# A change to a kernel

A Trainium2 kernel in raw Bass. Each change is traced through the code before it is run; then its result is given, and at the end why.

## The inputs

From the reference program:

~~~python
D_MODEL = 1024
BATCH = 1
SEQ = 256
DEPTH = 2
CHUNK = 64
CONV_CH = 512
CONV_WIDTH = 3
GLA_HEADS = 4
GLA_DK = 64
GLA_DV = 128
GLA_KW = GLA_HEADS * GLA_DK
GLA_VW = GLA_HEADS * GLA_DV
GATE_RANK = 16
GATE_NORMALIZER = 16.0
GATE_LOG_MIN = -1.0
MIX_WIDTH = CONV_CH + GLA_VW
IN_WIDTH = 3 * CONV_CH + 2 * GLA_KW + 2 * GLA_VW + GATE_RANK
IN_SPLITS = (
    CONV_CH,
    2 * CONV_CH,
    3 * CONV_CH,
    3 * CONV_CH + GLA_KW,
    3 * CONV_CH + 2 * GLA_KW,
    3 * CONV_CH + 2 * GLA_KW + GLA_VW,
    3 * CONV_CH + 2 * GLA_KW + 2 * GLA_VW,
)
D_FF = 2816
N_EXPERTS = 8
TOP_K = 2
D_FF_EXPERT = 2816
N_DENSE = (DEPTH + 1) // 2
N_MOE = DEPTH // 2
DEEPNORM_ALPHA = (2.0 * DEPTH) ** 0.25
DEEPNORM_BETA = (8.0 * DEPTH) ** -0.25
LN_EPS = 1e-5
RMS_EPS = 1e-6
N_A = DEPTH // 2
N_B = DEPTH - N_A
PLE_DIM = 256
FOX_HEADS = 16
FOX_HEAD_DIM = D_MODEL // FOX_HEADS
FOX_IN = 3 * D_MODEL + FOX_HEADS
FOX_GATE_BIAS = 3.0
MLA_HEADS = 16
QK_NOPE_DIM = 128
BLOCK_Q = 128
def setup_inputs(seed=0):
    out = dict(first_inputs(seed))
    for name, value in second_inputs(seed + 1).items():
        if name != "x":
            out[name + "_2"] = value
    return out
def setup_inputs(seed=0):
    import zlib
    import numpy as np
    out = dict(_drawn_inputs(seed))
    spreads = {}
    factors = {'gk_b': 8.0,
     'gla_norm_w': 5.828,
     'ple_b_gate_2': 8.0,
     'fox_b_f_2': 44.576,
     'mla_q_norm_2': 8.0,
     'kv_norm_2': 8.0}
    for name, (base, spread) in spreads.items():
        noise = np.random.default_rng([zlib.crc32(name.encode()), seed]).standard_normal(out[name].shape)
        drawn = base * np.exp(spread * noise) if base else spread * noise
        out[name] = __import__('jax').numpy.asarray(drawn.astype(out[name].dtype))
    for name, factor in factors.items():
        out[name] = (out[name] * factor).astype(out[name].dtype)
    return out
~~~

## The kernel

This version passes the check below. Parts that the changes do not touch are left out, as marked.

~~~python
from contextlib import ExitStack
import numpy as np
# ... lines 3 to 8 stand in the diff
AX = mybir.AxisListType
P = 128
S = 256
T = S // P
D = 1024
KD = D // P
DEPTH = 2
# ... lines 16 to 30 left out
FF = 2816
FU = 256
NU = FF // FU
EXPERTS = 8
# ... lines 35 to 40 left out
NOPE = 128
ROPE = 64
VH = 128
QLORA = 384
# ... lines 45 to 54 stand in the diff
for _name, _w in (("ident", P), ("shift1", P), ("shift2", P), ("cross1", P), ("cross2", P), ("cum", P),
                  ("suffix", P), ("tri", P), ("ones", P), ("causal", P), ("chunks", 2), ("experts", EXPERTS),
                  ("cos", T * ROPE // 2), ("sin", T * ROPE // 2), ("minushalf", T * HEADS)):
# ... lines 58 to 79 left out
    half = ROPE // 2
# ... lines 81 to 86 left out
class Tally:
    DELTA = {
# ... lines 89 to 92 left out
        "tr16": dict(tg=8),
        "gla": dict(g=22, tg=4, w=7, act=8, dve=6, pool=2, acc=1, free=1, src=1),
# ... lines 95 to 137 stand in the diff
    plan = stages()
    tallies = [Tally()]
    for kind, _ in plan:
        tallies.append(tallies[-1].after(kind))
    steps = [(kind, arg, t, plan[max(i - 1, 0)][0]) for i, ((kind, arg), t) in enumerate(zip(plan, tallies))]
    with ExitStack() as ctx:
        def sb(name, cols, dt=F32, rows=P):
            return ctx.enter_context(nc.sbuf_tensor(name, [rows, cols], dt))
        def sem(name):
            return ctx.enter_context(nc.semaphore(name))
        G = ctx.enter_context(nc.psum_tensor("G", [P, 2, 512], F32))
        TB = ctx.enter_context(nc.psum_tensor("TB", [P, 2, 512], F32))
        A = ctx.enter_context(nc.psum_tensor("A", [P, 4, 512], F32))
        wide = [sb(f"wide{i}", WSLOT) for i in range(RW)]
        down = [sb(f"down{i}", DSLOT) for i in range(RD)]
        xs = sb("x_tok", T * D)
        x = xs[:, :].rearrange("p (t c) -> p t c", t=T)
        lnp = sb("ln_params", 2 * D)
        con = sb("con", NCONST)
# ... lines 157 to 167 stand in the diff
        ident, ones = C("ident"), C("ones")
        def area(at, *shape):
            size = 1
            for s in shape:
                size *= s
            v = arena[:, at:at + size]
            if len(shape) == 2:
                v = v.rearrange("p (a b) -> p a b", a=shape[0])
            if len(shape) == 3:
                v = v.rearrange("p (a b c) -> p a b c", a=shape[0], b=shape[1])
            return v
        uT = area(0, 16, S)
        src = area(4096, T, D)
# ... lines 181 to 189 left out
        mod = area(BIG, 6, D)
        proj = area(BIG + 6144, T, 3088)
        convw = area(BIG + 12320, WIDTH, CONV)
        gnw = area(BIG + 13856, DV)
        glowT = area(BIG + 13984, S)
# ... lines 195 to 202 stand in the diff
        qrT = area(BIG + 12288, MLA_H // 2, S)
        cq = area(BIG, T, QLORA)
# ... lines 205 to 226 left out
        hid = hbuf[:, :].rearrange("p (b t f) -> p b t f", b=2, t=T)
        hidT = hT[:, :].rearrange("p (b f s) -> p b f s", b=2, f=2)
        sgt = sg[:, :].rearrange("p (t f) -> p t f", t=T)
# ... lines 230 to 247 left out
        route = small[:, 200:216].rearrange("p (t e) -> p t e", t=T)
        rtmp = small[:, 216:232].rearrange("p (t e) -> p t e", t=T)
        condB = area(4096, KD, P)
        g_done = sem("g_done")
        g_read = sem("g_read")
        t_done = sem("t_done")
        t_evac = sem("t_evac")
        acc_done = sem("acc_done")
        acc_free = sem("acc_free")
        down_used = sem("down_used")
        act_ready = sem("act_ready")
# ... lines 259 to 262 left out
        act_step = sem("act_step")
        wide_full = [sem(f"wide_full{i}") for i in range(RW)]
        down_full = [sem(f"down_full{i}") for i in range(RD)]
        s_con = sem("con_loaded")
        s_x = sem("x_loaded")
        s_c = sem("c_loaded")
        s_rout = sem("router_loaded")
        s_ada = sem("ada_bias_loaded")
        s_gla = sem("gla_params_loaded")
        s_ln = sem("ln_params_loaded")
# ... lines 273 to 281 stand in the diff
            if arg == "dense":
                return I["ffn_w_gate"][0], I["ffn_w_up"][0], I["ffn_w_down"][0]
# ... lines 284 to 288 left out
        def _(sp):
            released = []
            state_w = {"w": 0}
            def wait_slot():
                w = state_w["w"]
                if w >= RW:
                    s, v = released[w - RW]
                    sp.wait_ge(s, v)
            def fill(view_k, kt, cols, freed_by):
                wait_slot()
                w = state_w["w"]
                dst = wide[w % RW][:, 0:kt * cols].rearrange("p (k c) -> p k c", k=kt)
                cut = (kt + 1) // 2
                for a, b in ((0, cut), (cut, kt)):
                    sp.dma_start(dst[:, a:b], view_k[:, a:b]).then_inc(wide_full[w % RW], 16)
                released.append(freed_by)
# ... lines 305 to 316 stand in the diff
                    v = kview(I["ada_w"][arg])
                    for c in range(12):
# ... lines 319 to 324 left out
                elif kind in ("out1", "out2"):
                    name, i = arg
                    w_ap = {"w_out": I["w_out"], "fox": I["fox_w_o_2"], "mla": I["mla_w_o_2"]}[name][i]
                    v, kt = kview(w_ap), (KD if kind == "out1" else 2 * KD)
                    cols = WSLOT // kt
                    for c in range(D // cols):
# ... lines 331 to 372 stand in the diff
                    v = kview(I["fox_w_in_2"][0])
                    for c in range(6):
# ... lines 375 to 377 left out
                elif kind == "mla":
                    fill(kview(I["mla_w_dq_2"][0]), KD, QLORA, (g_done, n.g + 2))
                    v = I["mla_w_uq_2"][0].rearrange("(k p) h d -> p k (h d)", p=P)
                    cols = 4 * (NOPE + ROPE)
# ... lines 382 to 395 left out
        def _(pe):
            def open_g(g):
                if not isinstance(g, int) or g >= 2:
                    pe.wait_ge(g_read, g - 1)
            def open_t(tg):
                if not isinstance(tg, int) or tg >= 2:
                    pe.wait_ge(t_evac, tg - 1)
# ... lines 403 to 406 left out
            def mm(o, lhsT, rhs, start, stop):
                return nc.tensor.matmul(o, lhsT, rhs, start=start, stop=stop, skip_group_check=True)
            def tok(t):
                return slice(t * P, (t + 1) * P)
            def project(g, t, aT, kt, rhs_of, cols):
                open_g(g)
                for k in range(kt):
                    last = mm(G[:, g % 2, 0:cols], aT[:, k, tok(t)], rhs_of(k), k == 0, k == kt - 1)
                return last.then_inc(g_done, 1)
# ... lines 416 to 425 left out
            def attention(n, g0, tg0, act0, heads, rows, scores_of, vcols, free0):
                todo = [(t, h) for t in range(T) for h in range(heads)]
                per_t = len(todo) // T
                for i in range(len(todo) + 2):
# ... lines 430 to 437 left out
                    if i >= 2:
                        t, h = todo[i - 2]
                        pe.wait_ge(t_evac, tg0 + i - 1)
                        if i == 2:
                            pe.wait_ge(acc_free, free0)
                        if vcols == VH and t and h == 0:
                            pe.wait_ge(acc_free, free0 + 1)
# ... lines 445 to 449 left out
                            v = fv
                        for b in range(t + 1):
# ... lines 452 to 505 stand in the diff
                    if arg == 0:
                        pe.wait_ge(dve_ready, 1)
                    else:
                        pe.wait_ge(cond_again, 1)
                    for c in range(12):
                        g = n.g + c
                        wide_ready(n.w + c)
                        open_g(g)
                        wv = slot(n.w + c, KD, 512)
# ... lines 515 to 523 stand in the diff
                elif kind == "gla":
                    pe.wait_ge(t_evac, n.tg)
                    for c in range(6):
                        wide_ready(n.w + c)
                        wv = slot(n.w + c, KD, 512)
# ... lines 529 to 605 left out
                elif kind in ("out1", "out2"):
                    pe.wait_ge(t_evac, n.tg)
                    pe.wait_ge(acc_free, n.free)
                    kt = KD if kind == "out1" else 2 * KD
                    cols = WSLOT // kt
                    for c in range(D // cols):
                        wide_ready(n.w + c)
                        wv = slot(n.w + c, kt, cols)
                        half, at = divmod(c * cols, 512)
                        for t in range(T):
                            for k in range(kt):
                                last = mm(A[:, 2 * t + half, at:at + cols], uT[:, k, tok(t)], wv[:, k, :],
                                          k == 0, k == kt - 1)
# ... lines 619 to 634 stand in the diff
                    wv = slot(n.w, KD, KVLORA + ROPE)
                    for t in range(T):
# ... lines 637 to 640 left out
                elif kind == "fox":
                    pe.wait_ge(t_evac, n.tg)
                    for c in range(4):
                        wide_ready(n.w + c)
                        wv = slot(n.w + c, KD, 512)
# ... lines 646 to 746 left out
        def _(act):
# ... lines 748 to 751 left out
            def link(ins):
                step[0] += 1
                ins.then_inc(act_step, 1)
                act.wait_ge(act_step, step[0])
# ... lines 756 to 763 left out
            def sum_squares(g, t, h, cols, junk, signal):
                ins = nc.scalar.activation(junk, G[:, g % 2, h * cols:(h + 1) * cols], ACT.Square,
                                           accum_out=ssq[:, t, h:h + 1])
                if signal:
                    ins.then_inc(act_ready, 1)
            def attention(n, g0, tg0, act0):
                for i in range(33):
                    if i < 32:
                        t, h = divmod(i, 16)
                        act.wait_ge(g_read, g0 + i + 1)
                        nc.scalar.activation(probs[:, i % 2, 0:P * (t + 1)], scores[:, i % 2, 0:P * (t + 1)], ACT.Exp,
                                             bias=nmax[:, i % 2:i % 2 + 1], accum_out=rsum[:, t, h:h + 1]) \
                            .then_inc(act_ready, 1)
# ... lines 777 to 805 stand in the diff
                elif kind == "gla":
                    evac(n.tg, glowT[0:RANK, :], S, RANK)
# ... lines 808 to 811 left out
                    for t in range(T):
                        g = n.g + 16 + t
                        act.wait_ge(g_done, g + 1)
                        nc.scalar.activation(e3[:, t, 0:2 * KW], G[:, g % 2, 0:2 * KW], ACT.Exp)
                        nc.scalar.activation(e3[:, t, 2 * KW:3 * KW], G[:, g % 2, 0:KW], ACT.Exp, scale=-1.0) \
                            .then_inc(act_ready, 1)
                    evac(n.tg + 2, gqT)
                    evac(n.tg + 3, gkT)
                    for t in range(T):
                        act.wait_ge(g_read, n.g + 16)
                        nc.scalar.activation(proj[:, t, C_H:C_H + VW], proj[:, t, C_G:C_G + VW], ACT.Silu) \
                            .then_inc(act_ready, 1)
                    for t in range(T):
                        g = n.g + 20 + t
                        act.wait_ge(g_done, g + 1)
# ... lines 827 to 835 stand in the diff
                elif kind == "kvdown":
                    for t in range(T):
                        act.wait_ge(g_done, n.g + t + 1)
# ... lines 839 to 861 left out
        def _(pool):
# ... lines 863 to 897 left out
            for kind, arg, n, _ in steps:
# ... lines 899 to 901 left out
                    root(n.dve, 1)
                elif kind == "ln":
# ... lines 904 to 918 stand in the diff
            V = nc.vector
            step = [0]
            def link(ins):
                step[0] += 1
                ins.then_inc(dve_step, 1)
                dve.wait_ge(dve_step, step[0])
            def copy_out(g, dst, cols, scale=None):
                dve.wait_ge(g_done, g + 1)
                if scale is None:
                    V.tensor_copy(flat(dst), G[:, g % 2, 0:cols]).then_inc(g_read, 1)
# ... lines 929 to 968 left out
            def weighted(n, t, fox):
                dve.wait_ge(acc_done, n.acc + (1 if fox or t == 0 else 2))
                dve.wait_ge(act_ready, n.act + 2 + 16 * (t + 1))
                if fox:
                    link(V.reciprocal(rinv[:, :, :], rsum[:, :, :]))
                    for b in range(4):
                        tt, half = divmod(b, 2)
# ... lines 976 to 979 left out
                    last.then_inc(acc_free, 1)
                    dve.wait_ge(acc_free, n.free + 1)
                else:
                    link(V.reciprocal(rinv[:, t, :], rsum[:, t, :]))
                    for b in range(4):
                        last = V.tensor_tensor(
                            src2[:, t, b * 512:(b + 1) * 512].rearrange("p (h d) -> p h d", h=4),
                            A[:, b, :].rearrange("p (h d) -> p h d", h=4),
# ... lines 988 to 1010 stand in the diff
                    dve.wait_ge(act_ready, 1)
                    V.tensor_copy(condB, condT.unsqueeze(2).to_broadcast([P, KD, P])).then_inc(dve_ready, 1)
                    dve.wait_ge(s_x, 16)
                elif kind == "ada":
                    if arg:
                        V.tensor_copy(condB, condT.unsqueeze(2).to_broadcast([P, KD, P])).then_inc(cond_again, 1)
                    dve.wait_ge(s_ada, 16 * (arg + 1))
                    for c in range(12):
                        g = n.g + c
                        dst = mod[:, c // 2, (c % 2) * 512:(c % 2 + 1) * 512]
# ... lines 1021 to 1029 left out
                elif kind == "gla":
# ... lines 1031 to 1087 left out
                    for t in range(T):
# ... lines 1089 to 1094 left out
                        last.then_inc(g_read, 1)
                        dve.wait_ge(g_read, g + 1)
                        last = V.tensor_tensor(y, y, proj[:, t, C_H:C_H + VW], ALU.mult)
# ... lines 1098 to 1109 stand in the diff
                            if how == "mod":
                                link(V.scalar_tensor_tensor(out=delta, in0=mod[:, which, :], scalar=1.0, in1=acc,
                                                            op0=ALU.add, op1=ALU.mult))
                            else:
                                dve.wait_ge(act_ready, n.act - 1 + t)
# ... lines 1115 to 1126 left out
                    V.tensor_copy(nmax[0:1, 0:1], mv[0:1, 0, 0:1]).then_inc(acc_free, 1)
                    dve.wait_ge(s_ln, 32 * (n.ln + 1))
                    for t in range(T):
# ... lines 1130 to 1133 left out
                        last = V.scalar_tensor_tensor(out=xt, in0=xt, scalar=rstd[:, t, 0:1], in1=lnp[:, D:2 * D],
                                                      op0=ALU.mult, op1=ALU.add)
# ... lines 1136 to 1144 stand in the diff
                    dve.wait_ge(g_read, n.g + 2)
                    for t in range(T):
# ... lines 1147 to 1151 left out
                    dve.wait_ge(act_ready, n.act + 1)
# ... lines 1153 to 1253 left out
~~~

## The check

Each version is built for the chip and then run in the instruction-level simulator with its race detector on. The run must end, and the outputs must be finite and agree with the reference within bounds. A version can fail by a data race, a semaphore race, a deadlock, NaN or inf, wrong values, a read of memory that it has not written, or a refusal by the build. The simulator fills memory that was never written with NaN and refuses most reads of bytes that still belong to an earlier tile.

## Change 1, to the kernel above

~~~diff
--- before.py
+++ after.py
@@ -3,6 +3,7 @@
 import concourse.bass as bass
 from concourse import mybir
 F32 = mybir.dt.float32
+F32R = mybir.dt.float32r
 U32 = mybir.dt.uint32
 ALU = mybir.AluOpType
 ACT = mybir.ActivationFunctionType
@@ -45,10 +46,11 @@
 KVLORA = 256
 THETA = 10000.0
 MASKED = -1e30
-RW = 4
+RW = 2
 RD = 2
 WSLOT = 4096
 DSLOT = 2048
+PAIR = 2 * NU
 NEED_WIDE = 32
 CONST_COLS = {}
 _col = 0
@@ -95,43 +97,43 @@
         "out1": dict(w=2, acc=2),
         "out2": dict(w=4, acc=4),
         "ln": dict(dve=2, pool=2, free=1, src=1, ln=1),
-        "ffn": dict(g=2 * NU, tg=NU, w=NU, d=NU, act=2 * NU),
-        "moe": dict(g=2 * NU * EXPERTS, tg=NU * EXPERTS, w=NU * EXPERTS, d=NU * EXPERTS, act=2 * NU * EXPERTS),
+        "trs8": dict(tg=4, act=4),
+        "ffn": dict(g=2 * NU, tg=NU, w=NU, d=NU, act=3 * NU, lo=6 * NU),
+        "moe": dict(g=2 * NU * EXPERTS, tg=NU * EXPERTS, w=NU * EXPERTS, d=NU * EXPERTS, act=3 * NU * EXPERTS,
+                    lo=6 * NU * EXPERTS, free=EXPERTS),
         "router": dict(g=2, act=1, dve=1),
         "kvdown": dict(g=2, tg=2, w=1, act=2, dve=3, pool=2),
         "fox": dict(g=24 + 32, tg=1 + 32, w=7, act=2 + 32, dve=2, acc=1, free=1, src=1),
         "mla": dict(g=2 + 24 + 24 + 32, tg=2 + 4 + 32, w=7, act=2 + 32, dve=3, pool=2, acc=2, free=2, src=1),
         "ple": dict(g=4, tg=1, w=3, act=2, acc=1),
     }
-    FIELDS = ("g", "tg", "w", "d", "act", "dve", "pool", "acc", "free", "src", "ln")
     def __init__(self):
         self.g = self.tg = self.w = self.d = self.act = self.dve = 0
-        self.pool = self.acc = self.free = self.src = self.ln = 0
+        self.pool = self.acc = self.free = self.src = self.ln = self.lo = 0
     def after(self, kind):
         new = Tally()
-        e = dict(self.DELTA[kind])
-        new.g, new.tg = self.g + e.pop("g", 0), self.tg + e.pop("tg", 0)
-        new.w, new.d = self.w + e.pop("w", 0), self.d + e.pop("d", 0)
-        new.act, new.dve = self.act + e.pop("act", 0), self.dve + e.pop("dve", 0)
-        new.pool, new.acc = self.pool + e.pop("pool", 0), self.acc + e.pop("acc", 0)
-        new.free, new.src = self.free + e.pop("free", 0), self.src + e.pop("src", 0)
-        new.ln = self.ln + e.pop("ln", 0)
+        e = self.DELTA[kind]
+        new.g, new.tg = self.g + e.get("g", 0), self.tg + e.get("tg", 0)
+        new.w, new.d = self.w + e.get("w", 0), self.d + e.get("d", 0)
+        new.act, new.dve = self.act + e.get("act", 0), self.dve + e.get("dve", 0)
+        new.pool, new.acc = self.pool + e.get("pool", 0), self.acc + e.get("acc", 0)
+        new.free, new.src = self.free + e.get("free", 0), self.src + e.get("src", 0)
+        new.ln, new.lo = self.ln + e.get("ln", 0), self.lo + e.get("lo", 0)
         return new
 def stages():
     plan = [("start", 0)]
     for l in range(DEPTH):
         plan += [("ada", l), ("mod", 0), ("tr8", "src"), ("gla", l), ("tr8", "src"), ("out1", ("w_out", l)),
-                 ("ln", ("mod", 2)), ("mod", 3), ("tr8", "src")]
+                 ("ln", ("mod", 2)), ("mod", 3), ("trs8", "src")]
         plan += [("ffn", "dense")] if l % 2 == 0 else [("router", 0), ("moe", 0)]
         plan += [("ln", ("mod", 5))]
     for i in range(DEPTH):
-        plan += [("tr8", "x")]
         if i:
-            plan += [("kvdown", 0)]
-        plan += [("ffn", ("ffn1", i)), ("ln", ("half", 0)), ("tr8", "x")]
+            plan += [("tr8", "x"), ("kvdown", 0)]
+        plan += [("trs8", "x"), ("ffn", ("ffn1", i)), ("ln", ("half", 0)), ("tr8", "x")]
         plan += [("mla", 0), ("tr16", "src"), ("out2", ("mla", 0))] if i else \
                 [("fox", 0), ("tr8", "src"), ("out1", ("fox", 0))]
-        plan += [("ln", ("plain", 0)), ("tr8", "x"), ("ffn", ("ffn2", i)), ("ln", ("half", 0)),
+        plan += [("ln", ("plain", 0)), ("trs8", "x"), ("ffn", ("ffn2", i)), ("ln", ("half", 0)),
                  ("tr8", "x"), ("ple", i), ("ln", ("gate", 0))]
     return plan
 def build(nc, I, out):
@@ -157,11 +159,23 @@
         sg = sb("silu_gate", T * FU)
         hbuf = sb("hidden", 2 * T * FU)
         hT = sb("hidden_T", 2 * 2 * S)
+        hT_at = nc.sbuf_base - 4 * 4 * S
         small = sb("small", 256)
         idx8 = sb("expert_idx", T * 8, U32)
         routw = sb("router_w", KD * EXPERTS)
         BIG = 2 * 4096
-        arena = sb("arena", BIG + 15360)
+        ARENA = BIG + 15360 + 768
+        arena = sb("arena", ARENA)
+        arena_at = nc.sbuf_base - 4 * ARENA
+        def split_tensor(name, cols, at):
+            return nc.alloc_sbuf_tensor_at(name, [P, cols], F32R, offset=at)
+        uh = split_tensor("u_hi", KD * S, arena_at)
+        ul = split_tensor("u_lo", KD * S, arena_at + 4 * 2048)
+        hth = split_tensor("hidden_hi", 2 * S, hT_at)
+        htl = split_tensor("hidden_lo", 2 * S, hT_at + 4 * 2 * S)
+        piece_at = [arena_at + 4 * (BIG + 1024 * j) for j in (0, 1, 2, 3, 4, 6, 7, 8, 9, 10, 11, 12)]
+        w_hi = [split_tensor(f"w_hi{j}", 1024, piece_at[2 * j]) for j in range(6)]
+        w_lo = [split_tensor(f"w_lo{j}", 1024, piece_at[2 * j + 1]) for j in range(6)]
         def C(name):
             a, b = CONST_COLS[name]
             return con[:, a:b]
@@ -195,8 +209,9 @@
         gkw2 = area(BIG + 14240, KW)
         gkb = area(BIG + 14496, KW)
         cqT = area(2048, 3, S)
-        ckvT = area(2816, 2, S)
-        krT = area(3328, S)
+        ckvT = area(BIG + 15360, 2, S)
+        krT = area(BIG + 15872, S)
+        moe_sum = area(BIG + 13312, T, D)
         qnT = area(BIG, MLA_H, S)
         knT = area(BIG + 4096, MLA_H, S)
         vtok = area(BIG + 8192, T, 2 * D)
@@ -273,9 +288,31 @@
         s_attn = sem("attn_params_loaded")
         s_ple = sem("ple_params_loaded")
         s_out = sem("out_stored")
+        hi_ready = sem("hi_ready")
+        lo_ready = sem("lo_ready")
+        up_used = sem("up_used")
+        down0_used = sem("down0_used")
         cond_again = sem("cond_again")
         def ring_count(base, n, depth, need):
             return base * (need // depth) + need * (n // depth + 1)
+        def up_pieces(c, j):
+            if isinstance(c, int) and c == 0:
+                return j + 1
+            return c * 6 + (j - 1)
+        def down_pieces(c, f, units):
+            if isinstance(c, int) and c == units - 1:
+                return 6 * units - 1 + f
+            return c * 6 + (9 + f)
+        def roll(eng, units, step):
+            step(0, 0)
+            step(1, 1)
+            with eng.Fori(0, (units - 3) // 2) as i:
+                for j in (2, 3):
+                    step(j, i * 2 + j)
+            step(units - 1, units - 1)
+        def straight(eng, units, step):
+            for c in range(units):
+                step(c, c)
         def flat(ap):
             return {2: lambda a: a, 3: lambda a: a.rearrange("p a b -> p (a b)")}[len(ap.shape)](ap)
         def swiglu(arg):
@@ -305,12 +342,13 @@
                 state_w["w"] = w + 1
             def kview(w_ap):
                 return w_ap.rearrange("(k p) c -> p k c", p=P)
-            def unit(slot, dslot, gate, up, dn, at):
+            def load_up(slot, gate, up, at):
                 gv = wide[slot][:, :].rearrange("p (k h f) -> p k h f", k=KD, h=2)
                 sp.dma_start(gv[:, :, 0], kview(gate)[:, :, bass.ds(at, FU)]).then_inc(wide_full[slot], 16)
                 sp.dma_start(gv[:, :, 1], kview(up)[:, :, bass.ds(at, FU)]).then_inc(wide_full[slot], 16)
-                return (down[dslot][:, :].rearrange("p (f c) -> p f c", f=2),
-                        dn[bass.ds(at, FU), :].rearrange("(f p) c -> p f c", p=P))
+            def load_down(dslot, dn, at):
+                sp.dma_start(down[dslot][:, :].rearrange("p (f c) -> p f c", f=2),
+                             dn[bass.ds(at, FU), :].rearrange("(f p) c -> p f c", p=P)).then_inc(down_full[dslot], 16)
             sp.dma_start(con[:, :], I["con"]).then_inc(s_con, 16)
             for kind, arg, n, _ in steps:
                 if kind == "ada":
@@ -331,42 +369,54 @@
                         fill(v[:, :, c * cols:(c + 1) * cols], kt, cols, (acc_done, n.acc + c + 1))
                 elif kind == "ffn":
                     gate, up, dn = swiglu(arg)
-                    def ffn_unit(j, c):
-                        dst, dsrc = unit((n.w + j) % RW, (n.d + j) % RD, gate, up, dn, c * FU)
-                        sp.wait_ge(down_used, n.d - RD + 1 + c) if n.d or j >= RD else None
-                        sp.dma_start(dst, dsrc).then_inc(down_full[(n.d + j) % RD], 16)
-                    peel = NU % RW
-                    for c in range(peel):
-                        wait_slot()
-                        ffn_unit(c, c)
-                        released.append((g_done, n.g + 2 * c + 2))
-                        state_w["w"] += 1
-                    wait_slot()
-                    with sp.Fori(0, NU // RW) as i:
-                        for j in range(RW):
-                            sp.wait_ge(g_done, i * (2 * RW) + (n.g + 2 * (peel + j - RW + 1)))
-                            ffn_unit(peel + j, i * RW + (peel + j))
-                    for c in range(peel, NU):
-                        released.append((g_done, n.g + 2 * c + 2))
-                    state_w["w"] += NU - peel
+                    def step_in(j, c):
+                        if j >= RW:
+                            sp.wait_ge(lo_ready, up_pieces(c - RW, 3) + n.lo)
+                        load_up((n.w + j) % RW, gate, up, c * FU)
+                        if j:
+                            down_in(j - 1, c - 1)
+                    def down_in(j, c):
+                        if j >= RD:
+                            sp.wait_ge(lo_ready, down_pieces(c - RD, 1, NU) + n.lo)
+                        elif n.lo:
+                            sp.wait_ge(lo_ready, n.lo)
+                        load_down((n.d + j) % RD, dn, c * FU)
+                    for c in range(3):
+                        if c < RW:
+                            wait_slot()
+                            state_w["w"] += 1
+                            released.append((lo_ready, n.lo + up_pieces(c, 3)))
+                        step_in(c, c)
+                    with sp.Fori(0, (NU - 3) // 2) as i:
+                        for j in (3, 4):
+                            step_in(j, i * 2 + j)
+                    down_in(NU - 1, NU - 1)
+                    for c in range(RW, NU):
+                        released.append((lo_ready, n.lo + up_pieces(c, 3)))
+                    state_w["w"] += NU - RW
                 elif kind == "moe":
                     gates, ups, dns = I["moe_w_gate"][0], I["moe_w_up"][0], I["moe_w_down"][0]
-                    def moe_unit(e, at, u):
-                        dst, dsrc = unit((n.w + e) % RW, (n.d + e) % RD, gates[e], ups[e], dns[e], at)
-                        sp.wait_ge(down_used, u + (n.d - RD + 1))
-                        sp.dma_start(dst, dsrc).then_inc(down_full[(n.d + e) % RD], 16)
-                    for e in range(EXPERTS):
+                    for _ in range(RW):
                         wait_slot()
-                        moe_unit(e, 0, e)
-                        released.append((g_done, n.g + 2 * e + 2))
                         state_w["w"] += 1
-                    with sp.Fori(1, NU) as i:
-                        for e in range(EXPERTS):
-                            sp.wait_ge(g_done, i * (2 * EXPERTS) + (n.g + 2 * (e - RW + 1)))
-                            moe_unit(e, i * FU, i * EXPERTS + e)
-                    for u in range(EXPERTS, NU * EXPERTS):
-                        released.append((g_done, n.g + 2 * u + 2))
-                    state_w["w"] += (NU - 1) * EXPERTS
+                        released.append(None)
+                    with sp.Fori(0, EXPERTS // 2) as i:
+                        lo0 = i * (6 * PAIR) + n.lo
+                        for c in range(PAIR):
+                            sp.wait_ge(lo_ready, lo0 + up_pieces(c - RW, 3) if c >= RW else lo0)
+                            gate = gates[bass.ds(i * 2 + c // NU, 1)].rearrange("e d f -> (e d) f")
+                            up = ups[bass.ds(i * 2 + c // NU, 1)].rearrange("e d f -> (e d) f")
+                            load_up((n.w + c) % RW, gate, up, (c % NU) * FU)
+                            for b in ([c - 1] if c else []) + ([c] if c == PAIR - 1 else []):
+                                if b >= RD:
+                                    sp.wait_ge(lo_ready, lo0 + down_pieces(b - RD, 1, PAIR))
+                                dn = dns[bass.ds(i * 2 + b // NU, 1)].rearrange("e d f -> (e d) f")
+                                load_down((n.d + b) % RD, dn, (b % NU) * FU)
+                    for c in range(RW, NU * EXPERTS):
+                        in_last = c - (EXPERTS // 2 - 1) * PAIR
+                        released.append((lo_ready, n.lo + (EXPERTS // 2 - 1) * 6 * PAIR + up_pieces(in_last, 3))
+                                        if in_last >= 0 else None)
+                    state_w["w"] += NU * EXPERTS - RW
                 elif kind == "kvdown":
                     fill(kview(I["kv_w_down_2"]), KD, KVLORA + ROPE, (g_done, n.g + 2))
                 elif kind == "fox":
@@ -452,54 +502,61 @@
                             last = mm(o, pbT[:, i % 2, b, :], v[:, b, h * vcols:(h + 1) * vcols], b == 0, b == t)
                         if (i - 2) % per_t == per_t - 1 and (vcols == VH or t == T - 1):
                             last.then_inc(acc_done, 1)
-            def up_half(g, w, t, sl):
-                open_g(g)
-                wv = wide[sl][:, :].rearrange("p (k c) -> p k c", k=KD)
-                for k in range(KD):
-                    last = mm(G[:, t, :], uT[:, k, tok(t)], wv[:, k, :], k == 0, k == KD - 1)
-                last.then_inc(g_done, 1)
-            def turn_hidden(tg, par, g_after):
-                pe.wait_ge(g_read, g_after)
-                open_t(tg)
-                for f in range(2):
-                    for t in range(T):
-                        last = nc.tensor.transpose(TB[:, par, f * S + t * P:f * S + (t + 1) * P],
-                                                   hid[:, par, t, tok(f)], ident)
-                last.then_inc(t_done, 1)
-            def down_half(tg, par, dsl, full, first, final):
-                pe.wait_ge(t_evac, tg + 1)
-                pe.wait_ge(down_full[dsl], full)
-                dv = down[dsl][:, :].rearrange("p (f c) -> p f c", f=2)
-                for t in range(T):
+            uhv = uh[:, :].rearrange("p (k s) -> p k s", k=KD)
+            ulv = ul[:, :].rearrange("p (k s) -> p k s", k=KD)
+            hthv = hth[:, :].rearrange("p (f s) -> p f s", f=2)
+            htlv = htl[:, :].rearrange("p (f s) -> p f s", f=2)
+            def mm3(o, a_hi, a_lo, b_hi, b_lo, start, stop):
+                mm(o, a_hi, b_hi, start, False)
+                mm(o, a_hi, b_lo, False, False)
+                return mm(o, a_lo, b_hi, False, stop)
+            def run(n, units, walk, past, first_of, last_of, fresh_acc):
+                def up(j, c):
+                    for q in range(4):
+                        pe.wait_ge(lo_ready, past * 6 + up_pieces(c, q) + n.lo)
+                        if q == 0:
+                            open_g((c + past) * 2 + (n.g + 1))
+                        hi = w_hi[q][:, :].rearrange("p (k c) -> p k c", k=2)
+                        lo = w_lo[q][:, :].rearrange("p (k c) -> p k c", k=2)
+                        for kk in range(2):
+                            k = 2 * q + kk
+                            for t in range(T):
+                                last = mm3(G[:, t, :], uhv[:, k, tok(t)], ulv[:, k, tok(t)], hi[:, kk, :], lo[:, kk, :],
+                                           k == 0, k == KD - 1)
+                                if k == KD - 1:
+                                    last.then_inc(g_done, 1)
+                        if q < 3:
+                            last.then_inc(up_used, 1)
+                def down_product(j, c):
+                    if j in first_of:
+                        pe.wait_ge(acc_free, fresh_acc(j))
                     for f in range(2):
-                        for half in range(2):
-                            last = mm(A[:, 2 * t + half, :], hidT[:, par, f, tok(t)],
-                                      dv[:, f, half * 512:(half + 1) * 512], first and f == 0, final and f == 1)
-                last.then_inc(down_used, 1)
-            def ffn(n, total, body, peel):
-                def up_and_down(j, c, first):
-                    wr = n.w + j
-                    base = (c - j)
-                    pe.wait_ge(wide_full[wr % RW], ring_count(base, wr, RW, NEED_WIDE))
-                    up_half(c * 2 + n.g, wr, 0, wr % RW)
-                    if not first:
-                        turn_hidden(c + (n.tg - 1), (n.tg + j - 1) % 2, c * 2 + n.g)
-                    up_half(c * 2 + (n.g + 1), wr, 1, wr % RW)
-                    if not first:
-                        down_at(j - 1, c - 1, isinstance(c, int) and c == 1, False)
-                def down_at(j, c, opening, final):
-                    d = n.d + j
-                    down_half(c + n.tg, (n.tg + j) % 2, d % RD, ring_count(c - j, d, RD, 16), opening, final)
-                assert n.g % 2 == 0
-                for c in range(peel):
-                    if c == 1:
-                        pe.wait_ge(acc_free, n.free)
-                    up_and_down(c, c, c == 0)
-                with pe.Fori(0, (total - peel) // body) as i:
-                    for j in range(body):
-                        up_and_down(peel + j, i * body + (peel + j), False)
-                turn_hidden(n.tg + total - 1, (n.tg + total - 1) % 2, n.g + 2 * total)
-                down_at(total - 1, total - 1, False, True)
+                        pe.wait_ge(lo_ready, past * 6 + down_pieces(c, f, units) + n.lo)
+                        hi, lo = w_hi[4 + f], w_lo[4 + f]
+                        for t in range(T):
+                            for half in range(2):
+                                cols = slice(half * 512, half * 512 + 512)
+                                last = mm3(A[:, 2 * t + half, :], hthv[:, f, tok(t)], htlv[:, f, tok(t)],
+                                           hi[:, cols], lo[:, cols], j in first_of and f == 0, j in last_of and f == 1)
+                        last.then_inc(down_used if f else down0_used, 1)
+                def turn(j, c):
+                    tg = (c + past) + n.tg
+                    pe.wait_ge(g_read, (c + past) * 2 + (n.g + 2))
+                    open_t(tg)
+                    for f in range(2):
+                        for t in range(T):
+                            last = nc.tensor.transpose(TB[:, (n.tg + j) % 2, f * S + t * P:f * S + (t + 1) * P],
+                                                       hid[:, 0, t, tok(f)], ident)
+                    last.then_inc(t_done, 1)
+                def step(j, c):
+                    up(j, c)
+                    if j:
+                        pe.wait_ge(t_evac, (c + past) + n.tg)
+                        down_product(j - 1, c - 1)
+                    turn(j, c)
+                walk(pe, units, step)
+                pe.wait_ge(t_evac, past + (n.tg + units))
+                down_product(units - 1, units - 1)
             pe.wait_ge(s_con, 16)
             for kind, arg, n, before in steps:
                 if kind == "ada":
@@ -515,9 +572,11 @@
                         for k in range(KD):
                             last = mm(G[:, g % 2, :], condB[:, k, :], wv[:, k, :], k == 0, k == KD - 1)
                         last.then_inc(g_done, 1)
-                elif kind in ("tr8", "tr16"):
+                elif kind in ("tr8", "tr16", "trs8"):
                     pe.wait_ge(src_ready, n.src)
-                    kt = int(kind[2:])
+                    if kind == "trs8":
+                        pe.wait_ge(t_evac, n.tg)
+                    kt = 16 if kind == "tr16" else 8
                     view = x if arg == "x" else (src if kt == 8 else src2)
                     for j in range(kt // 2):
                         transposes(n.tg + j, [view[:, t, tok(2 * j + k)] for k in range(2) for t in range(T)])
@@ -619,16 +678,24 @@
                         last.then_inc(acc_done, 1)
                 elif kind == "ffn":
                     pe.wait_ge(t_evac, n.tg)
-                    ffn(n, NU, RW, NU % RW)
+                    run(n, NU, roll, 0, (0,), (NU - 1,), lambda j: n.free)
                 elif kind == "moe":
                     pe.wait_ge(t_evac, n.tg)
-                    ffn(n, NU * EXPERTS, EXPERTS, EXPERTS)
+                    with pe.Fori(0, EXPERTS // 2) as i:
+                        run(n, PAIR, straight, i * PAIR, (0, NU), (NU - 1, PAIR - 1),
+                            lambda j: i * 2 + (n.free + j // NU))
                 elif kind == "router":
                     pe.wait_ge(t_evac, n.tg)
                     pe.wait_ge(s_rout, 16)
                     rv = routw[:, :].rearrange("p (k e) -> p k e", k=KD)
                     for t in range(T):
-                        project(n.g + t, t, uT, KD, lambda k: rv[:, k, :], EXPERTS)
+                        g = n.g + t
+                        open_g(g)
+                        for k in range(KD):
+                            mm(G[:, g % 2, 0:EXPERTS], uhv[:, k, tok(t)].bitcast(F32), rv[:, k, :], k == 0, False)
+                            last = mm(G[:, g % 2, 0:EXPERTS], ulv[:, k, tok(t)].bitcast(F32), rv[:, k, :],
+                                      False, k == KD - 1)
+                        last.then_inc(g_done, 1)
                 elif kind == "kvdown":
                     pe.wait_ge(t_evac, n.tg)
                     wide_ready(n.w)
@@ -777,29 +844,53 @@
                     if i >= 1:
                         t = (i - 1) // 16
                         evac(tg0 + i - 1, pbT[:, (i - 1) % 2, 0:t + 1, :], P * (t + 1))
-            def ffn(n, total, body, peel):
-                def silu(c2, t):
-                    act.wait_ge(g_done, c2 + (n.g + t + 1))
-                    nc.scalar.activation(sgt[:, t, :], G[:, t, 0:FU], ACT.Silu).then_inc(act_ready, 1)
-                def turn(c, par):
-                    act.wait_ge(t_done, c + (n.tg + 1))
-                    nc.scalar.activation(hidT[:, par].rearrange("p f s -> p (f s)"), TB[:, par, :], ACT.Copy) \
-                        .then_inc(t_evac, 1)
-                def unit(j, c, first):
-                    silu(c * 2, 0)
-                    if not first:
-                        turn(c - 1, (n.tg + j - 1) % 2)
-                    silu(c * 2, 1)
-                for c in range(peel):
-                    unit(c, c, c == 0)
-                with act.Fori(0, (total - peel) // body) as i:
-                    for j in range(body):
-                        unit(peel + j, i * body + (peel + j), False)
-                turn(total - 1, (n.tg + total - 1) % 2)
+            def run(n, units, walk, past):
+                def piece(j, c, q):
+                    if q < 4:
+                        w = n.w + j
+                        act.wait_ge(wide_full[w % RW], ring_count((c - j) + past, w, RW, NEED_WIDE))
+                        raw = wide[w % RW][:, q * 1024:(q + 1) * 1024]
+                        if q < 3:
+                            act.wait_ge(up_used, (c + past) * 3 + (3 * n.d - 2 + q)) if j or n.d else None
+                        else:
+                            act.wait_ge(g_done, (c + past) * 2 + n.g)
+                    else:
+                        d = n.d + j
+                        act.wait_ge(down_full[d % RD], ring_count((c - j) + past, d, RD, 16))
+                        raw = down[d % RD][:, (q - 4) * 1024:(q - 3) * 1024]
+                        if n.d or j:
+                            act.wait_ge(down_used if q == 5 else down0_used, (c + past) + n.d)
+                    nc.scalar.activation(w_hi[q][:, :], raw, ACT.Copy).then_inc(hi_ready, 1)
+                def step(j, c):
+                    if j == 0:
+                        piece(0, c, 0)
+                        piece(0, c, 1)
+                    piece(j, c, 2)
+                    piece(j, c, 3)
+                    if j:
+                        piece(j - 1, c - 1, 4)
+                        piece(j - 1, c - 1, 5)
+                    if j < units - 1:
+                        piece(j + 1, c + 1, 0)
+                        piece(j + 1, c + 1, 1)
+                    for t in range(T):
+                        act.wait_ge(g_done, (c + past) * 2 + (n.g + t + 1))
+                        nc.scalar.activation(sgt[:, t, :], G[:, t, 0:FU], ACT.Silu).then_inc(act_ready, 1)
+                    act.wait_ge(t_done, (c + past) + (n.tg + 1))
+                    nc.scalar.activation(hth[:, :], TB[:, (n.tg + j) % 2, :], ACT.Copy).then_inc(act_ready, 1)
+                walk(act, units, step)
+                piece(units - 1, units - 1, 4)
+                piece(units - 1, units - 1, 5)
             for kind, arg, n, before in steps:
                 if kind == "start":
                     act.wait_ge(s_c, 16)
                     nc.scalar.activation(condT, cT, ACT.Silu).then_inc(act_ready, 1)
+                elif kind == "trs8":
+                    for j in range(4):
+                        tg = n.tg + j
+                        act.wait_ge(t_done, tg + 1)
+                        nc.scalar.activation(uh[:, j * 512:(j + 1) * 512], TB[:, tg % 2, :], ACT.Copy) \
+                            .then_inc(act_ready, 1)
                 elif kind in ("tr8", "tr16"):
                     for j in range(int(kind[2:]) // 2):
                         evac(n.tg + j, uT[:, 2 * j:2 * j + 2, :])
@@ -827,9 +918,10 @@
                         for h in range(HEADS):
                             sum_squares(g, t, h, DV, hbuf[:, t * VW + h * DV:t * VW + (h + 1) * DV], h == HEADS - 1)
                 elif kind == "ffn":
-                    ffn(n, NU, RW, NU % RW)
+                    run(n, NU, roll, 0)
                 elif kind == "moe":
-                    ffn(n, NU * EXPERTS, EXPERTS, EXPERTS)
+                    with act.Fori(0, EXPERTS // 2) as i:
+                        run(n, PAIR, straight, i * PAIR)
                 elif kind == "router":
                     act.wait_ge(dve_ready, n.dve + 1)
                     nc.scalar.activation(e2, gap, ACT.Exp).then_inc(act_ready, 1)
@@ -904,15 +996,14 @@
                     root(n.dve, 1)
                     pool.wait_ge(src_ready, n.src + 1)
                     load_ln(n.ln + 1)
-                    if n.ln == 0:
+                    if n.ln == 1:
                         load_gla(1)
-                    if n.ln == 1:
                         load_ada(1)
                     if n.ln == 2 * DEPTH - 1:
                         pool.dma_start(qnw, bc(I["mla_q_norm_2"][0])).then_inc(s_attn, 16)
                         pool.dma_start(kvnw, bc(I["kv_norm_2"])).then_inc(s_attn, 16)
                         pool.dma_start(bfrow[0:1, :], I["fox_b_f_2"]).then_inc(s_attn, 16)
-                    if arg[0] == "plain":
+                    if n.ln >= 2 * DEPTH and n.ln % 4 == 2:
                         load_ple((n.ln - 2 * DEPTH) // 4)
         @block.vector
         def _(dve):
@@ -988,23 +1079,53 @@
                             rinv[:, t, b * 4:b * 4 + 4].unsqueeze(2).to_broadcast([P, 4, VH]), ALU.mult)
                     last.then_inc(acc_free, 1)
                     dve.wait_ge(acc_free, n.free + 1 + t)
-            def ffn(n, total, body, peel, weighted_units):
-                def unit(j, c):
-                    par = (n.tg + j) % 2
-                    for t in range(T):
-                        dve.wait_ge(act_ready, c * 2 + (n.act + t + 1))
-                        if weighted_units:
-                            ins = V.scalar_tensor_tensor(out=hid[:, par, t, :], in0=sgt[:, t, :],
-                                                         scalar=route[:, t, j % EXPERTS:j % EXPERTS + 1],
+            def run(n, units, walk, past, route_of, drain_after, drained):
+                def piece(j, c, q):
+                    if q < 4:
+                        raw = wide[(n.w + j) % RW][:, q * 1024:(q + 1) * 1024]
+                        count = up_pieces(c, q)
+                    else:
+                        raw = down[(n.d + j) % RD][:, (q - 4) * 1024:(q - 3) * 1024]
+                        count = down_pieces(c, q - 4, units)
+                    dve.wait_ge(hi_ready, past * 6 + count + n.lo)
+                    V.tensor_tensor(w_lo[q][:, :], raw, w_hi[q][:, :].bitcast(F32), ALU.subtract).then_inc(lo_ready, 1)
+                def step(j, c):
+                    if j == 0:
+                        piece(0, c, 0)
+                        piece(0, c, 1)
+                    piece(j, c, 2)
+                    piece(j, c, 3)
+                    if j:
+                        piece(j - 1, c - 1, 4)
+                        piece(j - 1, c - 1, 5)
+                    if j < units - 1:
+                        piece(j + 1, c + 1, 0)
+                        piece(j + 1, c + 1, 1)
+                    for t in range(T):
+                        dve.wait_ge(act_ready, (c + past) * 3 + (n.act + t + 1))
+                        if route_of:
+                            ins = V.scalar_tensor_tensor(out=hid[:, 0, t, :], in0=sgt[:, t, :], scalar=route_of(j, t),
                                                          in1=G[:, t, FU:2 * FU], op0=ALU.mult, op1=ALU.mult)
                         else:
-                            ins = V.tensor_tensor(hid[:, par, t, :], sgt[:, t, :], G[:, t, FU:2 * FU], ALU.mult)
+                            ins = V.tensor_tensor(hid[:, 0, t, :], sgt[:, t, :], G[:, t, FU:2 * FU], ALU.mult)
                         ins.then_inc(g_read, 1)
-                for c in range(peel):
-                    unit(c, c)
-                with dve.Fori(0, (total - peel) // body) as i:
-                    for j in range(body):
-                        unit(peel + j, i * body + (peel + j))
+                    dve.wait_ge(act_ready, (c + past) * 3 + (n.act + 3))
+                    V.tensor_tensor(htl[:, :], TB[:, (n.tg + j) % 2, :], hth[:, :].bitcast(F32), ALU.subtract) \
+                        .then_inc(t_evac, 1)
+                    if j - 1 in drain_after:
+                        drain(j - 1, c - 1)
+                def drain(j, c):
+                    dve.wait_ge(down_used, (c + past) + (n.d + 1))
+                    dve.wait_ge(acc_free, drained(j))
+                    for t in range(T):
+                        acc = A[:, 2 * t:2 * t + 2, :].rearrange("p h c -> p (h c)")
+                        last = V.tensor_tensor(moe_sum[:, t, :], moe_sum[:, t, :], acc, ALU.add)
+                    last.then_inc(acc_free, 1)
+                walk(dve, units, step)
+                piece(units - 1, units - 1, 4)
+                piece(units - 1, units - 1, 5)
+                if units - 1 in drain_after:
+                    drain(units - 1, units - 1)
             for kind, arg, n, before in steps:
                 if kind == "start":
                     dve.wait_ge(s_con, 16)
@@ -1098,12 +1219,16 @@
                     last.then_inc(src_ready, 1)
                 elif kind == "ln":
                     how, which = arg
-                    if before == "ffn" or before == "moe":
+                    if before == "moe":
+                        dve.wait_ge(acc_free, n.free)
+                    elif before == "ffn":
                         dve.wait_ge(down_used, n.d)
                     else:
                         dve.wait_ge(acc_done, n.acc)
                     for t in range(T):
                         acc = A[:, 2 * t:2 * t + 2, :].rearrange("p h c -> p (h c)")
+                        if before == "moe":
+                            acc = moe_sum[:, t, :]
                         xt = x[:, t, :]
                         if how in ("mod", "gate"):
                             delta = src[:, t, :]
@@ -1136,9 +1261,17 @@
                     last.then_inc(src_ready, 1)
                     dve.wait_ge(src_ready, n.src + 1)
                 elif kind == "ffn":
-                    ffn(n, NU, RW, NU % RW, False)
+                    run(n, NU, roll, 0, None, (), None)
                 elif kind == "moe":
-                    ffn(n, NU * EXPERTS, EXPERTS, EXPERTS, True)
+                    link(V.memset(moe_sum, 0.0))
+                    with dve.Fori(0, EXPERTS // 2) as i:
+                        run(n, PAIR, straight, i * PAIR, lambda j, t: route[:, t, bass.ds(i * 2 + j // NU, 1)],
+                            (NU - 1, PAIR - 1), lambda j: i * 2 + (n.free + j // NU))
+                elif kind == "trs8":
+                    for j in range(4):
+                        dve.wait_ge(act_ready, n.act + j + 1)
+                        V.tensor_tensor(ul[:, j * 512:(j + 1) * 512], TB[:, (n.tg + j) % 2, :],
+                                        uh[:, j * 512:(j + 1) * 512].bitcast(F32), ALU.subtract).then_inc(t_evac, 1)
                 elif kind == "router":
                     for t in range(T):
                         copy_out(n.g + t, logit[:, t, :], EXPERTS)
~~~

### Trace

1. Diff in order.
   - Constants: F32R; RW 4→2; PAIR=22.
   - Tally: `trs8` (tg 4, act 4), ffn/moe act 3 and lo 6 per unit, moe free=8. `stages()` gives trs8 before every ffn and router, and a separate tr8 before kvdown.
   - Memory: arena +768 columns; F32R overlays uh, ul, hth, htl and six w_hi/w_lo pairs; ckvT and krT move; moe_sum added.
   - New semaphores hi_ready, lo_ready, up_used, down0_used; helpers up_pieces, down_pieces, roll, straight.
   - SP: ffn and moe loads gated by lo_ready.
   - PE: three-product `run`, trs8, router on uh/ul.
   - ACT: hi pieces, silu, hth, uh. DVE: lo pieces, hid, htl, drain, ul, memset, ln source.
   - Pool: load_gla(1) and load_ple later.

2. Layout. hT is 1024 columns, 4096 bytes, and `4 * 4 * S` = 4096; both bases are taken straight after their allocation. uh is 0..2047, ul 2048..4095, and src starts at 4096. Pieces lie at BIG+1024j, skipping j=5, so BIG+5120..6143, which is mod[5], survives for `ln ("mod", 5)`. The last piece ends at BIG+13312, where moe_sum begins; it ends at 15360. ckvT is 15360..15871 and krT 15872..16127, the end of the arena. Wide shrinks by 32 KiB per partition against 3 KiB of growth, so space is no question.

3. Does a piece overwrite live data? mod[3] and mod[4] are read by the mod stage. ACT's first piece follows its own trs8 wait on t_done, and PE opened trs8 with `pe.wait_ge(src_ready, n.src)`. convw, gnw, gkw2, gkb overlap the last piece or moe_sum; `load_gla(1)` now runs at n.ln==1, after the dense ffn, behind `pool.wait_ge(src_ready, n.src + 1)`. load_ple fires at n.ln 6 and 10, giving indices 0 and 1, after ffn2 in both. qnw, kvnw and bfrow are still loaded at n.ln==3, before ffn1; their addresses are in left-out lines, so whether they lie under a piece cannot be decided.

4. Piece order. Step 0 on ACT and DVE: (0,0..3), (1,0), (1,1) = counts 1..6. Step 1: (1,2)=7, (1,3)=8, (0,4)=9, (0,5)=10, (2,0)=11, (2,1)=12. `c * 6 + (j - 1)` gives 5..8 for c=1 and 11 for c=2; `c * 6 + (9 + f)` gives 9, 10 for c=0. Last step, units=11: (10,2)=61, (10,3)=62, (9,4)=63, (9,5)=64, then (10,4)=65, (10,5)=66; the special case gives 65 and 66. Six per unit matches `lo=6 * NU`. For units=22 the end is 132 = 6*PAIR.

5. Loop coverage. roll runs 0, 1, then four trips of (2,3) giving 2..9, then 10. SP runs 0..2, four trips of (3,4) giving 3..10, then the last down. Wide ring: base c-j = 2i adds 2i*16 = 32 per trip, one fill per slot. With past=22i the addition is 352 = 11 fills of 32. Down adds 8 per base unit, 176 per pair of experts = 11*16. These agree.

6. Reuse of w_hi/w_lo. Unit c, q<3 waits up_used ≥ 3(c+n.d)-2+q; for c=1, n.d=0, q=0 that is 1, the increment after unit 0's q=0 products, the last being kk=1, t=1. q=3 waits g_done ≥ 2c+n.g, both G tiles of unit c-1. Down pieces wait for c+n.d uses in each of down0_used and down_used. PE matmuls complete in program order per the Trainium skill's tensor-engine page, so the last increment covers the earlier reads.

7. Raw slot reuse. SP unit 2 waits lo_ready 4, unit 3 waits 8, down 2 waits 10. DVE's lo subtraction follows hi_ready, so ACT's read is also finished. Moe c=0,1 wait lo0, all the previous trip's pieces. The first two also take wait_slot, which covers non-ffn users. The None entries in `released` stand only at units before the last pair; later stages index its last two.

8. Is there a cycle? ACT (1,0) needs up_used 1, which PE gives during up(0). Silu(0) → hid → `turn(0)` → hth → htl needs nothing later. PE up(1) needs lo 8, with ACT (1,3) needing g_done n.g+2, already given. down_product(0) needs lo 9, 10; SP loads down 0 with step 1. ACT (2,0) needs up_used 4, given by up(1) q=0. Last step: SP's final down waits lo 58, down 8's release, which precedes it. The chain advances.

9. Single hid and hth buffers. DVE writes hid(1) only after waiting for hth(0), which followed t_done of turn(0). ACT writes hth(1) after t_done(1), and turn(1) stands after down_product(0) on PE. TB is read by ACT first, then by DVE after act_ready, and PE reopens a bank at t_evac ≥ tg-1. ACT reads G bank t before DVE does; PE writes neither until g_read ≥ 2c+n.g. No bank collision appears.

10. t_evac now has ACT and DVE as incrementers. Could both be pending? trs8 adds `pe.wait_ge(t_evac, n.tg)` before its transposes, and run ends with `pe.wait_ge(t_evac, past + (n.tg + units))`. Every hand-over is drained by those two waits.

11. MoE drains. At j=11 DVE waits down_used for unit 10, adds, and increments acc_free. PE's down_product(11) waits 2i+n.free+1 in step 12. DVE reaches the drain before pieces (12,2), while down_product(10) precedes turn(11), so neither blocks the other. Two per trip by four trips is 8 = EXPERTS. ln then waits acc_free n.free on moe_sum. The memset is linked, and each drain waits for the preceding one's increment.

12. Operands. TB minus hth has one PSUM input; w pieces have both inputs in SBUF from partition 0. F32R matmul operands are written as F32R by ACT and DVE. Products use 512 fp32 columns, one bank, with start on the bank's first product only. Router reads uh and ul as F32 after t_evac n.tg. The register-indexed scalar `route[:, t, bass.ds(...)]` keeps [P,1]; the Trainium skill does not say how such a scalar lowers.

13. RW=2 elsewhere: ada, gla and out1 consume slots one at a time in the printed loops; fox and mla are only partly shown, ple is not. kvdown before trs8: ACT overwrites uh after a later t_done, behind PE's reads, and ckvT now lies clear of ul.

14. Forecast: every count and hand-over traced closes. The riskiest access is ACT overwriting w_hi while PE may still read it, closed by up_used, g_done and the two down semaphores. Residual doubt rests on the attention parameters' address, left-out stages under two slots, and the dynamic scalar. A pass is expected.

Verdict before the run: it passes the check (chance of passing: 79 in 100).

### Result

The version passed the check.

## Why change 1 passed

A near version failed with a data race:

~~~text
RaceCondition: Single-core race (core 0)
WRITE(down1) without proper synchronization with prior op READ(down1) which is DVE instruction #1140, but this WRITE is only synchronized with DVE instructions through #1139. The current op is SDMA packets on HWDGE queue of SP (qSPDynamicHW) engines 0,1,2,3,4,5,6,7,8,9,10,11,12,13,14,15 (#386 on engine 0).
Prior Instruction I-12532 : DVE TensorTensor wait:S[hi_ready]>=R[DVE_tmp_12529] out=[dt.float32r@w_lo4_63_set:[[1024, 128], [1, 1024]]] in=[dt.float32@down1_set:[[2048, 128], [1, 1024]], dt.float32@w_hi4_57_set:[[1024, 128], [1, 1024]]] op=AluOpType.subtract  update:S[lo_ready]++1
[cut]
~~~

From that version to this one:

~~~diff
--- before.py
+++ after.py
@@ -379,4 +379,6 @@
                         if j >= RD:
                             sp.wait_ge(lo_ready, down_pieces(c - RD, 1, NU) + n.lo)
+                        elif n.lo:
+                            sp.wait_ge(lo_ready, n.lo)
                         load_down((n.d + j) % RD, dn, c * FU)
                     for c in range(3):
~~~

The weak place is the first down load of an `ffn` that follows another expert stage. Likely the near run failed at the first `ffn` after `moe`. There n.d = 11 + 88 = 99, so unit 0 loads `down1`. The last `moe` reader of that slot is unit 20 of the final pair, whose pieces complete as lo counts 129 and 130.

Without the differing lines, `down_in(0, 0)` has no wait of its own. SP has only passed `wait_slot`, whose latest bound is `up_pieces(21, 3)` = 128. DVE issues piece (20,4) immediately after (21,3). The message shows this gap: SP is synchronised through #1139, while #1140 reads `down1` and writes `w_lo4`.

The added `sp.wait_ge(lo_ready, n.lo)` demands every earlier subtraction, 129 and 130 included. Each subtraction waits on `hi_ready`, so ACT's read of the slot is finished as well. Loads with j >= RD have the `down_pieces` wait, and `moe` has `lo0`.

The starting kernel read these slots on PE and guarded them with `down_used` under `if n.d or j >= RD`. The rule comes from the code and the message: refilling a DMA slot whose last reader is a compute instruction of another engine needs a wait that covers that reader. A wait for the other ring's reader does not supply it when it stops short of that last reader.

The trace in hindsight. The forecast was right. Step 7 came nearest: it checked raw slot reuse through units 2 and 3, down 2 and the `moe` trips, with correct counts. It never tested the first down load of a later `ffn`, which the near version shows to be the real risk (the second follows unit 2's wait for `up_pieces(0, 3) + n.lo`, which already covers it); `elif n.lo` was never quoted. Step 14 called the `w_hi` overwrite the riskiest access instead. Steps 3 and 13 rest on left-out addresses and stages, and step 12 left open how the dynamic scalar lowers. The pass settles those for the checker only; a chip run is not run.

To carry over. When the last reader of a DMA ring moves to another engine and semaphore, check the first refill of each slot at every stage boundary against the last piece read from that slot, and count whether waits taken for a different ring stop one piece short.
